# A change to a kernel

A Trainium2 kernel in raw Bass. Each change is traced through the code before it is run; then its result is given, and at the end why.

## The inputs

From the reference program:

~~~python
D_MODEL = 1024
BATCH = 1
SEQ = 1024
DEPTH = 2
N_MIXERS = 2
PLE_DIM = 256
EPS = 1e-6
NEG_BIG = -1e30
A_HEADS = 16
A_KV_HEADS = 4
A_GROUP = A_HEADS // A_KV_HEADS
A_HEAD_DIM = D_MODEL // A_HEADS
A_WIDTH = A_HEADS * A_HEAD_DIM
A_KV_WIDTH = A_KV_HEADS * A_HEAD_DIM
A_IN = A_WIDTH + 2 * A_KV_WIDTH + A_WIDTH
WINDOW = 128
BLOCK = 128
B_HEADS = 16
B_NOPE = 64
B_ROPE = 32
B_VDIM = 64
B_WIDTH = B_HEADS * B_VDIM
Q_LORA = 384
KV_LORA = 256
B_IN = Q_LORA + KV_LORA + B_ROPE + B_WIDTH
ROPE_THETA = 10000.0
Q_BLOCK = 128
N_A = (DEPTH + 1) // 2
N_B = DEPTH // 2
DEPTH_2 = 1
SSM_HEADDIM = 64
SSM_HEADS = 16
SSM_INNER = SSM_HEADS * SSM_HEADDIM
SSM_GROUPS = 2
SSM_HPG = SSM_HEADS // SSM_GROUPS
SSM_STATE = 64
CONV_K = 4
CHUNK = 128
CONV_DIM = SSM_INNER + 2 * SSM_GROUPS * SSM_STATE
ATT_HEADS = 8
ATT_HEADDIM = 128
ATT_INNER = ATT_HEADS * ATT_HEADDIM
N_BRANCHES = 2
IN_COLS = int(sum(IN_SPLITS))
_drawn_inputs = setup_inputs
def setup_inputs(seed=0):
    out = dict(first_inputs(seed))
    for name, value in second_inputs(seed + 1).items():
        if name != "x":
            out[name + "_2"] = value
    return out
def setup_inputs(seed=0):
    import zlib
    import numpy as np
    out = dict(_drawn_inputs(seed))
    spreads = {}
    factors = {'norm_g': 4.57,
     'a_sink': 45.376,
     'b_q_norm': 8.0,
     'b_kv_norm': 8.0,
     'ple_norm_g': 4.572,
     'b_ada_2': 7.773,
     'norm_w_2': 4.378,
     'conv_b_2': 25.476,
     'd_skip_2': 38.096,
     'ssm_norm_w_2': 6.324,
     'b_gate_2': 31.485}
    for name, (base, spread) in spreads.items():
        noise = np.random.default_rng([zlib.crc32(name.encode()), seed]).standard_normal(out[name].shape)
        drawn = base * np.exp(spread * noise) if base else spread * noise
        out[name] = __import__('jax').numpy.asarray(drawn.astype(out[name].dtype))
    for name, factor in factors.items():
        out[name] = (out[name] * factor).astype(out[name].dtype)
    return out
~~~

## The kernel

This version passes the check below. Parts that the changes do not touch are left out, as marked.

~~~python
from contextlib import ExitStack
import concourse.bass as bass
from concourse import mybir
F32 = mybir.dt.float32
F32R = mybir.dt.float32r
ALU = mybir.AluOpType
ACT = mybir.ActivationFunctionType
AX = mybir.AxisListType.X
P = 128
T = 1024
H = 512
EPS = 1e-6
# ... lines 13 to 18 left out
PLE_ORDER = [("gate", 0), ("ple", 0)] + [(nm, n) for n in range(1, 6) for nm in ("ple", "gate")] + [
# ... lines 20 to 23 left out
def weight_plan():
# ... lines 25 to 39 left out
    def ple(j):
# ... lines 41 to 45 left out
        for nm, n in PLE_ORDER:
# ... lines 47 to 72 left out
    W = "w_in_2"
# ... lines 74 to 83 left out
        for nm, c in (("fq", Q_ATT), ("fk", K_ATT), ("fv", V_ATT)):
            add(nm, W, None, 1024, (c + 128 * h, c + 128 * h + 128))
    for nm, n in GP_ORDER:
# ... lines 87 to 96 left out
VOFF = {}
_o = 0
for _n, _w in VECS:
    VOFF[_n] = _o
    _o += _w
NV = _o
class Flow:
    def __init__(self, nc, stack, table):
        self.nc, self.stack, self.table = nc, stack, table
        self.at, self.sems, self.count, self.owner, self.last, self.seen = {}, {}, {}, {}, {}, {}
# ... lines 107 to 111 left out
    def up(self, e, name, *key, by=1):
        what = name[2:] if name[:2] in ("a ", "b ", "c ") else name.split("/")[0]
        s = self.sem(what)
        assert self.owner.setdefault(what, id(e)) == id(e), name
        self.count[what] += by
        assert (name, *key) not in self.at, (name, *key)
        self.at[(name, *key)] = (what, self.count[what])
        self.last[id(e)] = (what, self.count[what])
        return s, by
    def landed(self, e, name, *key):
        return self.up(e, name, *key, by=16)
    def wait_ge(self, e, *event):
        if self.table is None:
            return
        name, value = self.table[event]
        if self.seen.get((id(e), name), 0) < value:
            self.seen[id(e), name] = value
            e.wait_ge(self.sem(name), value)
# ... lines 130 to 136 left out
        self.at[key] = self.last[id(e)]
def program(nc, io, table):
    xT, pT, wflat, wada, vecs, rows, cst, abias, tabs, out = io
    stack = ExitStack()
    with stack:
        on = Flow(nc, stack, table)
        pe, dv, ac, po, sp = nc.tensor, nc.vector, nc.scalar, nc.gpsimd, nc.sync
        PLAN = weight_plan()
        NW = len(PLAN)
        WOFF = [0]
        for it in PLAN:
            WOFF.append(WOFF[-1] + P * block_width(it))
        BLK = {}
        for i, it in enumerate(PLAN):
# ... lines 151 to 154 left out
        def at(off, shape, dt=F32):
            names[0] += 1
            return nc.alloc_sbuf_tensor_at(f"t{names[0]}", shape, dt, offset=off)
# ... lines 158 to 162 left out
        def sb(shape, dt=F32):
            cur[0] += size(shape)
            return at(cur[0] - size(shape), shape, dt)
# ... lines 166 to 174 left out
        ps = stack.enter_context(nc.psum_tensor("ps", [P, 8, H], F32))
# ... lines 176 to 183 left out
        idr = sb([P, P], F32R)
        mnr = sb([P, P], F32R)
        ones = sb([P, P])
        vec = sb([P, NV])
        row = sb([P, 16])
        eps = sb([P, 2])
        RA = sb([P, T])
        TMPO = cur[0]
# ... lines 192 to 197 stand in the diff
        YO = OO + 32768
        Uh, Ul = at(UO, [P, 8, T], F32R), at(UO + 32768, [P, 8, T], F32R)
        OG = at(OO, [P, 8, T])
        hT = at(YO, [P, 8, T])
        U2h, U2l = at(OO, [P, 8, T], F32R), at(YO + 32768, [P, 8, T], F32R)
        RC, RB = at(YO + 65536, [P, T]), at(229344 - 4096, [P, T])
        def v(name, k):
            return vec[:, VOFF[name] + k:VOFF[name] + k + 1]
# ... lines 206 to 213 left out
        freed = [[] for _ in range(8)]
        turn = {}
        def next_bank(*bs):
            turn[bs] = turn.get(bs, -1) + 1
            return bs[turn[bs] % len(bs)]
        def wait_bank(b):
# ... lines 220 to 226 stand in the diff
                if i >= 2:
                    on.wait_ge(sp, low(i - 2), i - 2)
                sp.dma_start(raw[i % 2][:, 0:n], wflat[WOFF[i]:WOFF[i] + P * n].rearrange("(p c) -> p c", p=P)) \
                    .then_inc(*on.landed(sp, f"w{i % 2}", i))
        def w_hi(i):
            if i < NW:
                n = block_width(PLAN[i])
# ... lines 234 to 237 left out
        def w_lo(e, i):
            if i < NW and e is (dv if low(i) == "wlo_dv" else po):
                n = block_width(PLAN[i])
                on.wait_ge(e, "whi", i)
                e.tensor_tensor(wlo[i % 2][:, 0:n], raw[i % 2][:, 0:n], whi[i % 2][:, 0:n], ALU.subtract) \
                    .then_inc(*on.up(e, low(i), i))
        def block(i):
            nk = PLAN[i][3] // P
            n = block_width(PLAN[i])
            return nk, n // nk, *(w[i % 2][:, 0:n].rearrange("p (k m) -> p k m", k=nk) for w in (whi, wlo))
        def mm(o, l, r, start, stop):
            return pe.matmul(o, l, r, start=start, stop=stop)
        def mm3(o, lh, ll, rh, rl, first, last):
# ... lines 251 to 269 stand in the diff
            for event in need:
                on.wait_ge(pe, *event)
            mm(ps[:, b, :], ones[:, :], acc[:, half(hf)], True, True).then_inc(*on.up(pe, "sums/tot", st, hf))
            freed[b] = [("ln", st, hf)]
        def rstd(st, hf, b, acc, n):
            on.wait_ge(ac, "sums/tot", st, hf)
# ... lines 276 to 281 stand in the diff
        def transpose4(o, src):
            for c in range(4):
                t = pe.transpose(o[:, c * P:(c + 1) * P], src[:, c * P:(c + 1) * P], ident)
            return t
        bank = {}
        mneg = tmp[0][:, 0:P]
        def setup():
            sp.dma_start(vec[:, :], vecs).then_inc(*on.landed(sp, "cst", 0))
            sp.dma_start(csb[:, :, :], cst[0:2].rearrange("a p n -> p a n")).then_inc(*on.landed(sp, "cst", 1))
            sp.dma_start(mneg, cst[2]).then_inc(*on.landed(sp, "cst", 2))
            sp.dma_start(row[:, :], rows[:, 576:592]).then_inc(*on.landed(sp, "cst", 3))
            w_load(0)
            w_load(1)
            for k in range(8):
                sp.dma_start(hT[:, k, :], xT[k * P:(k + 1) * P, :]).then_inc(*on.landed(sp, f"x{k}", "A"))
# ... lines 297 to 318 left out
        AV, AZ, AK, AQ = BLK["av"], BLK["az"], BLK["ak"], BLK["aq"]
# ... lines 320 to 371 left out
        def stage_a():
            turns = [(0, 0), (0, 1), (1, 0), (1, 1)]
            T_sq = tmps([((k, hf), ("acc", "A", k, hf)) for k in range(1, 8) for hf in range(2)])
# ... lines 375 to 377 left out
            def tensor():
                for k in range(8):
                    for j in range(2):
                        nk, m, wh, wl = block(AV[j])
# ... lines 382 to 393 left out
                order = [6, 7, 0, 1, 2, 3, 4, 5]
# ... lines 395 to 406 left out
            def scalar():
# ... lines 408 to 422 left out
                for kind, n in pieces:
                    for hf in range(2):
                        if hf:
                            w_hi({"k": AK, "q": AQ}[kind][n] + 2)
                        for q in turns[2 * hf:2 * hf + 2] if kind == "k" else ():
                            on.wait_ge(ac, "vT", *q)
                            on.wait_ge(ac, "acc", "A", 7, 1)
# ... lines 430 to 432 left out
            def vector():
                w_lo(dv, 0)
                w_lo(dv, 1)
                for k in range(8):
                    for hf in range(2):
                        x = hT[:, k, half(hf)]
                        on.wait_ge(dv, "uh", "A", k, hf)
                        dv.scalar_tensor_tensor(Ul[:, k, half(hf)], x, v("norm_g0", k), Uh[:, k, half(hf)], ALU.mult, ALU.subtract) \
                            .then_inc(*on.up(dv, "ul", "A", k, hf))
                        if k:
                            on.wait_ge(dv, "sq", "A", k, hf)
                            if k > 1:
# ... lines 445 to 456 stand in the diff
                            on.wait_ge(dv, "vh", *q)
                            to, src = turned(q, 1)
# ... lines 459 to 461 left out
            def gpsimd():
                for i in AV + [AK[0]] + AQ[0:2]:
                    w_lo(po, i + 2)
            def sync():
                for r in range(4):
                    on.wait_ge(sp, "acc", "A", 7, 1)
                    sp.dma_start(bia[:, r, :], abias[r]).then_inc(*on.landed(sp, f"ab{r}", 0))
# ... lines 469 to 487 left out
        for g in range(1, A_KV):
            A_SPLIT[8 * g - 3] = [("q", 2 * g, 0)]
            A_SPLIT[8 * g - 2] = [("k", g, 0)]
# ... lines 491 to 496 stand in the diff
            return lo_b, hi_b - lo_b + 1, (lo_b - b + 1) * P
        def stage_attn_a():
# ... lines 499 to 502 left out
            def block_done(i):
                return [{"z": AZ, "k": AK, "q": AQ}[kind][n] for kind, n, hf in A_BACK.get(i, ()) if hf]
            def tensor():
                for i in range(NA + 3):
# ... lines 507 to 513 left out
                    if 2 <= i < NA + 2:
                        turn_p(i - 2)
                    for kind, n, hf in A_BACK.get(i, ()):
# ... lines 517 to 522 stand in the diff
                lo_b, nb, c0 = around(i)
                nk = nb * P
                for n in range(2):
# ... lines 526 to 567 left out
            def scalar():
                def exps(i):
                    nk, S, M = around(i)[1] * P, sc[i % 3], sm[i % 3]
# ... lines 571 to 592 left out
                for i in range(NA + 3):
# ... lines 594 to 600 left out
                        out_low(i - 3)
                    for kind, n, hf in A_BACK.get(i - 1, ()):
                        if kind == "z":
# ... lines 604 to 610 stand in the diff
                        og_hi(k, 0)
                        og_hi(k, 1)
                on.ends(ac, "end attn A", "ac")
                for k, hf in og_order[12:]:
                    og_hi(k, hf)
                on.ends(ac, "end og A", "ac")
            def vector():
                def maximum(i, r):
                    g = i // 8
                    lo_b, nb, c0 = around(i)
                    nk, S, M = nb * P, sc[i % 3], sm[i % 3]
# ... lines 622 to 645 left out
                def inverse(i):
                    M = sm[i % 3]
# ... lines 648 to 693 left out
            def gpsimd():
                def normalized(i):
                    nk, S, M = around(i)[1] * P, sc[i % 3], sm[i % 3]
                    on.wait_ge(po, "a inv", i)
                    for r in range(4):
                        on.wait_ge(po, "a exp", i, r)
                        po.tensor_scalar(S[:, r, 0:nk], S[:, r, 0:nk], M[:, 20 + r:21 + r], 1.0, ALU.mult, ALU.mult).then_inc(*on.up(po, "a probs", i, r))
                def gated(i):
                    g = i // 8
                    on.wait_ge(po, "a sum", i)
                    on.wait_ge(po, "z", "A", 2 * g + 1, i % 8 // 4)
# ... lines 705 to 716 left out
                on.ends(po, "end attn A", "po")
                for k, hf in og_order[12:]:
                    og_lo(po, k, hf)
# ... lines 720 to 732 stand in the diff
                ac.activation(Uh[:, k, half(hf)], OG[:, k, half(hf)], ACT.Copy).then_inc(*on.up(ac, "uh", "O", k, hf))
            def og_lo(e, k, hf):
                name = low_of(og_order, k, hf)
                if e is (dv if name == "ul" else po):
                    on.wait_ge(e, "uh", "O", k, hf)
                    e.tensor_tensor(Ul[:, k, half(hf)], OG[:, k, half(hf)], Uh[:, k, half(hf)], ALU.subtract).then_inc(*on.up(e, name, "O", k, hf))
            tensor()
            scalar()
# ... lines 741 to 758 stand in the diff
                            w_lo(dv, blocks[n] + 2)
                        on.wait_ge(dv, "mm", blocks[n], hf)
                        on.wait_ge(dv, f"x{n}", st)
                        dv.tensor_tensor(h, ps[:, bank[blocks[n], hf], :], h, ALU.add).then_inc(*on.up(dv, "h", st, n, hf))
                        if n:
                            on.wait_ge(dv, "sq", st, n, hf)
                            if n > 1:
                                on.wait_ge(dv, "acc", st, n - 1, hf)
                            dv.tensor_tensor(RA[:, half(hf)], RA[:, half(hf)], T_sq[n, hf][0], ALU.add).then_inc(*on.up(dv, "acc", st, n, hf))
# ... lines 768 to 773 stand in the diff
                        h, to = hT[:, n, half(hf)], RA[:, half(hf)]
                        if hf:
                            w_hi(blocks[n] + 2)
                        on.wait_ge(ac, "h", st, n, hf)
# ... lines 778 to 783 left out
                        ac.activation(to, h, ACT.Square).then_inc(*on.up(ac, "sq", st, n, hf))
                        ac.activation(U2h[:, n, half(hf)], h, ACT.Identity, scale=v(gain, n)).then_inc(*on.up(ac, "uh", st, n, hf))
            def gpsimd():
                for i in blocks:
                    w_lo(po, i + 2)
            def sync():
                for k in range(8):
                    if k == 0:
                        for stage, of in hload[1]:
                            after(sp, stage, of=of)
# ... lines 794 to 810 stand in the diff
            GATE, PLE = BLK["gate"][8 * j:8 * j + 8], BLK["ple"][8 * j:8 * j + 8]
            blocks = [(nm, n, (GATE if nm == "gate" else PLE)[n]) for nm, n in PLE_ORDER]
            steps, rows_done, had = [], [], set()
            for nm, n, i in blocks:
                for hf in range(2):
                    done = ("gate" if nm == "ple" else "ple", n, hf) in had
# ... lines 817 to 821 left out
            for m in range(len(rows_done) + 1):
                if m < len(rows_done):
                    users.append((("gate", *rows_done[m]), ("h2", j, *rows_done[m])))
# ... lines 825 to 827 left out
                        users.append((("sq2", *rows_done[m - 1]), ("acc", "C", *rows_done[m - 1])))
            T_ = tmps(users)
# ... lines 830 to 874 stand in the diff
                        bank[i, hf] = lin(i, hf, next_bank(4, 5, 6, 7), Ph, Pl, need_p, [("gated", j, n, hf)])
                    if done and (n, hf) in firsts:
                        tbank[hf] = next_bank(4, 5, 6, 7)
                        total(st, hf, tbank[hf], RA, ("acc", st, 7, hf))
                on.ends(pe, "end ple", j, "pe")
            def vector():
                on.wait_ge(dv, "p_hi", j, 0)
                dv.tensor_tensor(Pl[:, 0, :], praw[0][:, :], Ph[:, 0, :], ALU.subtract).then_inc(*on.up(dv, "p_lo", j, 0))
# ... lines 883 to 890 stand in the diff
                        on.wait_ge(dv, "rstd", st, hf)
                        on.wait_ge(dv, *before)
                        dv.tensor_tensor(t, ps[:, bank[GATE[n], hf], :], RA[:, half(hf)], ALU.mult).then_inc(*on.up(dv, "gate scaled", j, n, hf))
                        on.wait_ge(dv, "gate", j, n, hf)
                        on.wait_ge(dv, "mm", PLE[n], hf)
# ... lines 896 to 903 stand in the diff
                if (n, hf) not in firsts:
                    on.wait_ge(dv, name, st_, n, hf)
                    earlier = [x for x in rows_done[:rows_done.index((n, hf))] if x[1] == hf and x not in firsts]
# ... lines 907 to 910 left out
            def read_on_vector(n, hf):
# ... lines 912 to 914 left out
                else:
                    on.wait_ge(dv, "uh", nxt, n, hf)
                    dv.scalar_tensor_tensor(Ul[:, n, half(hf)], hT[:, n, half(hf)], v("norm_g1", n), Uh[:, n, half(hf)], ALU.mult, ALU.subtract) \
                        .then_inc(*on.up(dv, "ul", nxt, n, hf))
# ... lines 919 to 936 left out
            def scalar():
# ... lines 938 to 940 left out
                for nm, n, i, hf, done, prev in steps:
                    if hf:
                        w_hi(i + 2)
                    if done:
# ... lines 945 to 948 left out
                        ac.activation(t, t, ACT.Sigmoid).then_inc(*on.up(ac, "gate", j, n, hf))
# ... lines 950 to 953 left out
            def gpsimd():
                on.wait_ge(po, "p_hi", j, 1)
                po.tensor_tensor(Pl[:, 1, :], praw[1][:, :], Ph[:, 1, :], ALU.subtract).then_inc(*on.up(po, "p_lo_po", j, 1))
                for nm, n, i, hf, done, _ in steps:
                    if hf:
                        w_lo(po, i + 2)
                    if done:
                        h = hT[:, n, half(hf)]
                        on.wait_ge(po, "gated", j, n, hf)
                        on.wait_ge(po, "uh", st, n, hf)
                        on.wait_ge(po, "ul", st, n, hf)
                        po.tensor_tensor(h, h, T_["gate", n, hf][0], ALU.add).then_inc(*on.up(po, "h2", j, n, hf))
                on.ends(po, "end ple", j, "po")
            def sync():
# ... lines 968 to 983 stand in the diff
                    on.wait_ge(sp, "h2", j, n, 0)
                    on.wait_ge(sp, "h2", j, n, 1)
                    sp.dma_start(hd[n], hT[:, n, :]).then_inc(*on.landed(sp, "hd", n))
# ... lines 987 to 1023 left out
        def stage_b():
# ... lines 1025 to 1029 left out
            T_sq = tmps([((w, k, hf), ("acc", w, k, hf)) for w, k, _ in lat if k for hf in range(2)])
# ... lines 1031 to 1034 left out
            every = tuple(range(8))
# ... lines 1036 to 1066 left out
                            dv.tensor_tensor(acc[:, half(hf)], acc[:, half(hf)], T_sq[w, k, hf][0], ALU.add).then_inc(*on.up(dv, "acc", w, k, hf))
# ... lines 1068 to 1134 left out
            def gpsimd():
# ... lines 1136 to 1142 left out
                for hf in range(2):
                    if hf:
                        w_lo(po, LR + 2)
                    k0 = [t[64:96, half(hf)] for t in Ks[0]]
# ... lines 1147 to 1439 left out
        def stage_split_b():
            order = [(k, hf) for hf in range(2) for k in range(8)]
            def ready(e, k, hf):
                after(e, "end attn B")
                on.wait_ge(e, "b og", 4 * (2 * k + 1) + 2 * hf + 1)
            for k, hf in order:
                ready(ac, k, hf)
                ac.activation(Uh[:, k, half(hf)], OG[:, k, half(hf)], ACT.Copy).then_inc(*on.up(ac, "uh", "P", k, hf))
            for e in (dv, po):
                after(e, "end attn B")
                for k, hf in order:
                    name = low_of(order, k, hf)
                    if e is (dv if name == "ul" else po):
                        on.wait_ge(e, "uh", "P", k, hf)
                        e.tensor_tensor(Ul[:, k, half(hf)], OG[:, k, half(hf)], Uh[:, k, half(hf)], ALU.subtract).then_inc(*on.up(e, name, "P", k, hf))
            on.ends(dv, "end og B", "dv")
            on.ends(ac, "end og B", "ac")
            on.ends(po, "end og B", "po")
            return order
# ... lines 1459 to 1465 stand in the diff
        BT, CT = X([P, T]), X([P, T])
        XDT = X([P, 8, H])
        BK = X([P, 8, P])
        CB = X([P, 8, P])
        PS = X([P, 8, H])
        MLO = OO + 32768 + 8192 + 16384 + 4096 + 4096 + 16384
# ... lines 1472 to 1480 left out
        every = tuple(range(8))
        need_c = lambda k, hf: [("uh", "C", k, hf), ("ul", "C", k, hf)]
        def stage_norm():
            rows_ = [(k, hf) for hf in range(2) for k in range(8)]
            T_ = tmps([((k, hf), ("ul", "C", k, hf)) for k, hf in rows_])
# ... lines 1486 to 1490 left out
            def vector():
# ... lines 1492 to 1506 left out
                for k in range(8):
                    for hf in range(2):
                        h = hT[:, k, half(hf)]
                        on.wait_ge(dv, "rstd", "D", hf)
                        dv.scalar_tensor_tensor(h, h, v("fng", k), RB[:, half(hf)], ALU.mult, ALU.mult).then_inc(*on.up(dv, "x2 out", k, hf))
            def low_part(k, hf):
                on.wait_ge(dv, "uh", "C", k, hf)
                dv.scalar_tensor_tensor(Ul[:, k, half(hf)], T_[k, hf][0], ada[:, k:k + 1], Uh[:, k, half(hf)], ALU.add, ALU.subtract) \
                    .then_inc(*on.up(dv, "ul", "C", k, hf))
            def scalar():
                for hf in range(2):
                    on.wait_ge(ac, "norm/both", hf)
                    ac.activation(RC[:, half(hf)], RC[:, half(hf)], ACT.Ln, bias=eps[:, 1:2], scale=1.0 / T).then_inc(*on.up(ac, "ln", "C", hf))
# ... lines 1520 to 1526 stand in the diff
                    ac.activation(Uh[:, k, half(hf)], T_[k, hf][0], ACT.Identity, bias=ada[:, k:k + 1]).then_inc(*on.up(ac, "uh", "C", k, hf))
                for hf in range(2):
# ... lines 1529 to 1532 left out
            def sync():
                for k in range(8):
                    on.wait_ge(sp, "x2 out", k, 1)
                    sp.dma_start(x2d[k], hT[:, k, :]).then_inc(*on.landed(sp, "x2d", k))
# ... lines 1537 to 1544 left out
        def stage_conv():
# ... lines 1546 to 1597 left out
            def softplus():
# ... lines 1599 to 1603 left out
                S, E, D, Q = s_[:, :], e_[:, :], d_[:, :], q_[:, :]
# ... lines 1605 to 1623 left out
            def sums():
                on.wait_ge(dv, "sums/cum")
                dv.tensor_scalar(nacs[:, :], ps[:, bank["cum"], 0:192], -1.0, None, ALU.mult).then_inc(*on.up(dv, "steps/cum out", 0))
                dv.tensor_copy(tot[:, :], ps[:, bank["cum"], 192:384]).then_inc(*on.up(dv, "steps/cum out", 1))
                on.wait_ge(dv, "steps/cum out", 1)
                dv.tensor_tensor(dec[:, :, :], tv[:, :, 0:16], nv[:, :, 0:16], ALU.add).then_inc(*on.up(dv, "steps/cum dec"))
                dv.memset(noff[:, 0, :], 0.0).then_inc(*on.up(dv, "steps/noff", 0))
                for c in range(1, 8):
                    on.wait_ge(dv, "steps/noff", c - 1)
                    dv.tensor_tensor(noff[:, c, :], noff[:, c - 1, :], tv[:, c - 1, 16:24], ALU.subtract).then_inc(*on.up(dv, "steps/noff", c))
# ... lines 1634 to 1927 left out
        Y = region(YO)
        YS = Y([P, 8, T], F32R), Y([P, 8, T], F32R)
        def stage_ssm_out():
# ... lines 1931 to 1936 stand in the diff
                for n in range(8):
                    for hf in range(2):
                        bank[GS[n], hf] = lin(GS[n], hf, next_bank(*every), Uh, Ul, need_c, [("gate s", n, hf)])
                        if n == 0:
                            bank["S", hf] = next_bank(*every)
# ... lines 1942 to 1947 stand in the diff
                    for k in range(8):
                        ac.activation(YS[0][:, k, half(hf)], XS[:, k, half(hf)], ACT.Identity, scale=v("ssn", k)).then_inc(*on.up(ac, "uh", "S", k, hf))
                for n in range(8):
                    for hf in range(2):
# ... lines 1952 to 1956 left out
                        ac.activation(to, ps[:, bank[GS[n], hf], :], ACT.Sigmoid, bias=bgn[:, n:n + 1]).then_inc(*on.up(ac, "gate s", n, hf))
# ... lines 1958 to 1961 left out
            def vector():
                for hf in range(2):
                    for k in range(8):
                        on.wait_ge(dv, "uh", "S", k, hf)
                        dv.scalar_tensor_tensor(YS[1][:, k, half(hf)], XS[:, k, half(hf)], v("ssn", k), YS[0][:, k, half(hf)], ALU.mult, ALU.subtract) \
                            .then_inc(*on.up(dv, "ul", "S", k, hf))
                for n in range(8):
                    for hf in range(2):
                        to = T_[n, hf][0]
# ... lines 1971 to 1976 stand in the diff
                    for hf in range(2):
                        if hf:
                            w_lo(po, GS[n] + 2)
                        to = T_[n, hf][0]
                        on.wait_ge(po, "gate s", n, hf)
                        on.wait_ge(po, "rstd", "S", hf)
                        po.tensor_tensor(to, to, RA[:, half(hf)], ALU.mult).then_inc(*on.up(po, "gate s normed", n, hf))
                    w_lo(po, PSM[n] + 2)
                on.ends(po, "end ssm", "po")
            def sync():
                for n in range(8):
                    w_load(GS[n] + 4)
                    for hf in range(2):
                        if hf:
# ... lines 1991 to 1996 stand in the diff
            gpsimd()
            sync()
        stage_ssm_out()
        Y = region(YO)
# ... lines 2001 to 2008 left out
        def stage_attn_c():
            FZ, FQ, FK, FV, GA = BLK["fz"], BLK["fq"], BLK["fk"], BLK["fv"], BLK["ga"]
# ... lines 2011 to 2047 left out
            def head(h, s, b):
                if parts[s]:
                    W, hf = parts[s]
                    frees = {id(FQ): [("fq_lo", h, hf)], id(FK): [("fk_lo", h, hf)], id(FV): [("vf", h, hf)]}[id(W)]
# ... lines 2052 to 2061 left out
            def scores(i):
                h, b = divmod(i, 8)
                s, w = h % 2, i % 2
                nk, qs = width(i), slice(b * P, b * P + P)
# ... lines 2066 to 2070 left out
                for c in range((nk + H - 1) // H):
                    k0, k1 = c * H, min(nk, c * H + H)
# ... lines 2073 to 2100 left out
            def scalar():
# ... lines 2102 to 2109 left out
                for i in range(NF + 4):
# ... lines 2111 to 2116 left out
                    if 1 <= i < NF + 1:
                        nk, S, c0 = width(i - 1), Pf[(i - 1) % 3], 4 * ((i - 1) % 4)
# ... lines 2119 to 2166 left out
            def vector():
# ... lines 2168 to 2171 left out
                for i in range(NF + 4):
# ... lines 2173 to 2183 left out
                    if i < NF:
                        h = i // 8
                        nk, S, c0, w = width(i), Pf[i % 3], 4 * (i % 4), i % 2
# ... lines 2187 to 2195 left out
                    if 1 <= i < NF + 1:
                        nk, S, c0 = width(i - 1), Pf[(i - 1) % 3], 4 * ((i - 1) % 4)
# ... lines 2198 to 2240 left out
        def stage_merge():
            GA, PA = BLK["ga"], BLK["pa"]
            order = [(k, hf) for hf in range(2) for k in range(8)]
# ... lines 2244 to 2354 left out
        def stage_end():
            CO = BLK["co"]
            T_sq = tmps([((n, hf), ("acc", "E", n, hf)) for n in range(1, 8) for hf in range(2)])
            def tensor():
                for n in range(8):
                    for hf in range(2):
                        mid = (lambda: first_total(0)) if (n, hf) == (7, 1) else None
# ... lines 2362 to 2378 left out
                            dv.tensor_tensor(RA[:, half(hf)], RA[:, half(hf)], T_sq[n, hf][0], ALU.add).then_inc(*on.up(dv, "acc", "E", n, hf))
# ... lines 2380 to 2422 left out
def build(nc, xT, pT, wflat, wada, vecs, rows, cst, abias, tabs, out):
    aps = (xT, pT, wflat, wada, vecs, rows, cst, abias, tabs)
    draft = type(nc)("TRN2", target_bir_lowering=False, num_devices=1)
    io = [draft.dram_tensor(f"in_{n}", a.shape, F32, kind="ExternalInput").ap() for n, a in enumerate(aps)]
    io.append(draft.dram_tensor("out0", out.shape, F32, kind="ExternalOutput").ap())
# ... lines 2428 to 2477 left out
~~~

## The check

Each version is built for the chip and then run in the instruction-level simulator with its race detector on. The run must end, and the outputs must be finite and agree with the reference within bounds. A version can fail by a data race, a semaphore race, a deadlock, NaN or inf, wrong values, a read of memory that it has not written, or a refusal by the build. The simulator fills memory that was never written with NaN and refuses most reads of bytes that still belong to an earlier tile.

## Change 1, to the kernel above

~~~diff
--- before.py
+++ after.py
@@ -192,6 +192,7 @@
         tmp = [sb([P, H]) for _ in range(4)]
         ada = sb([P, 24])
         gsc = sb([P, 8])
+        cs = sb([P, 8])
         bgn = vec[:, VOFF["bg"]:VOFF["bg"] + 16]
         UO = cur[0]
         OO = UO + 65536
@@ -220,7 +221,7 @@
             for event in freed[b]:
                 on.wait_ge(pe, *event)
         def low(i):
-            return "wlo_dv" if i < 2 or PLAN[i][0] in ("ple", "gate") else "wlo_po"
+            return "wlo_dv" if i < 4 or PLAN[i][0] in ("ple", "gate") else "wlo_po"
         def w_load(i):
             if i < NW:
                 n = block_width(PLAN[i])
@@ -251,19 +252,21 @@
             mm(o, lh, rh, first, False)
             mm(o, lh, rl, False, False)
             return mm(o, ll, rh, False, last)
-        def lin(i, hf, b, hi, lo, need, frees, mid=None):
+        def lin(i, hf, b, hi, lo, need, frees, mid=None, k0=0, k1=None):
             nk, m, wh, wl = block(i)
             on.wait_ge(pe, "whi", i)
             on.wait_ge(pe, low(i), i)
-            wait_bank(b)
-            for k in range(nk):
+            if k0 == 0:
+                wait_bank(b)
+            for k in range(k0, nk if k1 is None else k1):
                 for event in need(k, hf):
                     on.wait_ge(pe, *event)
                 if mid is not None and k == 5:
                     mid()
                 t = mm3(ps[0:m, b, :], wh[:, k, :], wl[:, k, :], hi[:, k, half(hf)], lo[:, k, half(hf)], k == 0, k == nk - 1)
-            t.then_inc(*on.up(pe, "mm", i, hf))
-            freed[b] = list(frees)
+            if k1 is None:
+                t.then_inc(*on.up(pe, "mm", i, hf))
+                freed[b] = list(frees)
             return b
         def total(st, hf, b, acc, *need):
             wait_bank(b)
@@ -276,6 +279,41 @@
             ac.activation(acc[:, half(hf)], ps[:, b, :], ACT.Ln, bias=eps[:, 0:1], scale=1.0 / n).then_inc(*on.up(ac, "ln", st, hf))
             on.wait_ge(ac, "ln", st, hf)
             ac.activation(acc[:, half(hf)], acc[:, half(hf)], ACT.Exp, scale=-0.5).then_inc(*on.up(ac, "rstd", st, hf))
+        def modulation(p, adr, acc):
+            def load(k):
+                for x in range(2):
+                    if k >= len(adr):
+                        on.wait_ge(sp, "adm", p, k - len(adr), x)
+                    c = 2 * p + x
+                    sp.dma_start(adr[k % len(adr)][:, x, :], wada[k * P:(k + 1) * P, c * H:(c + 1) * H]).then_inc(*on.landed(sp, f"ada{2 * (k % 3) + x}", p, k))
+            def step(k):
+                for x in range(2):
+                    on.wait_ge(dv, f"ada{2 * (k % 3) + x}", p, k)
+                    if k == 0:
+                        on.wait_ge(dv, "cs")
+                        dv.tensor_scalar(acc[:, x, :], adr[0][:, x, :], cs[:, 0:1], None, ALU.mult).then_inc(*on.up(dv, "adm", p, k, x))
+                    else:
+                        on.wait_ge(dv, "adm", p, k - 1, x)
+                        dv.scalar_tensor_tensor(acc[:, x, :], adr[k % len(adr)][:, x, :], cs[:, k:k + 1], acc[:, x, :], ALU.mult, ALU.add) \
+                            .then_inc(*on.up(dv, "adm", p, k, x))
+            def sums(b):
+                bank["ada", p] = b
+                wait_bank(b)
+                on.wait_ge(pe, "adm", p, 7, 1)
+                for n in range(8):
+                    t = mm(ps[:, b, n:n + 1], acc[:, n // 4, (n % 4) * P:(n % 4 + 1) * P], ones[:, 0:1], True, True)
+                t.then_inc(*on.up(pe, "sums/ada", p))
+                freed[b] = [("ada", p)]
+            def sums_out():
+                on.wait_ge(dv, "sums/ada", p)
+                to = ada[:, 8 * p:8 * p + 8]
+                dv.tensor_tensor(to, ps[:, bank["ada", p], 0:8], vec[:, VOFF["bada"] + 8 * p:VOFF["bada"] + 8 * p + 8], ALU.add).then_inc(*on.up(dv, "ada", p))
+                if p == 1:
+                    on.wait_ge(dv, "ada", 1)
+                    dv.scalar_tensor_tensor(gsc[:, :], to, 1.0, vec[:, VOFF["nw2"]:VOFF["nw2"] + 8], ALU.add, ALU.mult).then_inc(*on.up(dv, "ada", "n"))
+                    on.wait_ge(dv, "ada", "n")
+                    dv.tensor_tensor(gsc[:, :], gsc[:, :], vec[:, VOFF["fng"]:VOFF["fng"] + 8], ALU.mult).then_inc(*on.up(dv, "ada", "g"))
+            return load, step, sums, sums_out
         def after(e, *stage, of=("pe", "dv", "ac", "po")):
             for who in of:
                 on.wait_ge(e, *stage, who)
@@ -445,12 +483,15 @@
                                 on.wait_ge(dv, "acc", "A", k - 1, hf)
                             dv.tensor_tensor(RA[:, half(hf)], RA[:, half(hf)], T_sq[k, hf][0], ALU.add).then_inc(*on.up(dv, "acc", "A", k, hf))
                 for j in range(2):
+                    if j:
+                        w_lo(dv, AV[0] + 2)
                     for hf in range(2):
                         on.wait_ge(dv, "mm", AV[j], hf)
                         on.wait_ge(dv, "rstd", "A", hf)
                         to, before = T_v[j, hf]
                         on.wait_ge(dv, *before)
                         dv.tensor_tensor(to, ps[:, bank[AV[j], hf], :], RA[:, half(hf)], ALU.mult).then_inc(*on.up(dv, "vs", j, hf))
+                w_lo(dv, AV[1] + 2)
                 for kind, n in pieces:
                     for hf in range(2):
                         for q in turns[2 * hf:2 * hf + 2] if kind == "k" else ():
@@ -491,6 +532,13 @@
             A_SPLIT[8 * g - 1] = [("q", 2 * g + 1, 0)]
             A_SPLIT[8 * g] = [("q", 2 * g, 1), ("k", g, 1)]
             A_SPLIT[8 * g + 1] = [("q", 2 * g + 1, 1)]
+        AO = BLK["ao"]
+        A_TAIL = {31: [(0, 0, 0, 2)], 32: [(0, 0, 2, 3), (0, 1, 0, 3)], 33: [(0, 0, 3, 4), (0, 1, 3, 4), (1, 0, 0, 4)],
+                  34: [(0, 0, 4, 5), (0, 1, 4, 5), (1, 0, 4, 5), (1, 1, 0, 5)]}
+        og_order = [(k, hf) for k in range(6) for hf in range(2)] + [(6, 0), (7, 0), (6, 1), (7, 1)]
+        def low_of(order, k, hf):
+            return "ul_po" if order.index((k, hf)) % 3 == 2 else "ul"
+        need_og = lambda k, hf: [("uh", "O", k, hf), (low_of(og_order, k, hf), "O", k, hf)]
         def around(i):
             b = i % 8
             lo_b, hi_b = max(b - 1, 0), min(b + 1, 7)
@@ -517,6 +565,8 @@
                         project_a(kind, n, hf, 5)
                     if i == 27:
                         on.ends(pe, "U free", "pe")
+                    for x, hf, k0, k1 in A_TAIL.get(i, ()):
+                        lin(AO[x], hf, (5, 2, 3, 4)[2 * x + hf], Uh, Ul, need_og, [], None, k0, k1)
                 on.ends(pe, "end attn A", "pe")
             def scores(i, r):
                 g, b = divmod(i, 8)
@@ -604,7 +654,7 @@
                             on.wait_ge(ac, "zs", "A", n, hf)
                             ac.activation(OG[:, n, half(hf)], OG[:, n, half(hf)], ACT.Silu).then_inc(*on.up(ac, "z", "A", n, hf))
                             if (n, hf) == (0, 0):
-                                ac.activation(gsc[:, :], vec[:, VOFF["c"]:VOFF["c"] + 8], ACT.Silu).then_inc(*on.up(ac, "cs"))
+                                ac.activation(cs[:, :], vec[:, VOFF["c"]:VOFF["c"] + 8], ACT.Silu).then_inc(*on.up(ac, "cs"))
                     if 2 <= i < NA + 2:
                         pt_hi(i - 2)
                     for k in og_parts(i):
@@ -720,13 +770,13 @@
                 on.ends(po, "end og A", "po")
             def sync():
                 for i in range(NA):
-                    for j in block_done(i):
-                        w_load(j + 4)
                     if i % 8 == 7 and i + 1 < NA:
                         g = (i + 1) // 8
                         for r in range(4):
                             on.wait_ge(sp, "a max", i, r)
                             sp.dma_start(bia[:, r, :], abias[4 * g + r]).then_inc(*on.landed(sp, f"ab{r}", g))
+                    for j in block_done(i):
+                        w_load(j + 4)
             def og_hi(k, hf):
                 on.wait_ge(ac, "U free", "pe")
                 on.wait_ge(ac, "a og_po", 8 * (k // 2) + 4 * hf + 3)
@@ -741,18 +791,22 @@
             vector()
             gpsimd()
             sync()
-        og_order = [(k, hf) for k in range(6) for hf in range(2)] + [(6, 0), (7, 0), (6, 1), (7, 1)]
-        def low_of(order, k, hf):
-            return "ul_po" if order.index((k, hf)) % 3 == 2 else "ul"
         stage_attn_a()
-        def stage_out(st, blocks, need, gain, hload, may_write):
+        def stage_out(st, blocks, need, gain, hload, may_write, third, begun):
+            ada_load, ada_step, ada_sums, ada_out = modulation(
+                third, [at(OO + 20480 + 4096 * x, [P, 2, H]) for x in range(3)], at(YO + 32768 + 28672, [P, 2, H]))
             T_sq = tmps([((n, hf), ("acc", st, n, hf)) for n in range(1, 8) for hf in range(2)])
             def tensor():
                 for n in range(8):
                     for hf in range(2):
-                        bank[blocks[n], hf] = lin(blocks[n], hf, next_bank(0, 1, 2, 3), Uh, Ul, need, [("h", st, n, hf)])
+                        b, k0 = (begun[n, hf], 5) if (n, hf) in begun else (next_bank(0, 1, 2, 3), 0)
+                        bank[blocks[n], hf] = lin(blocks[n], hf, b, Uh, Ul, need, [("h", st, n, hf)], None, k0)
+                    if n == 5:
+                        ada_sums(6)
             def vector():
                 for n in range(8):
+                    if n == 7:
+                        ada_out()
                     for hf in range(2):
                         h = hT[:, n, half(hf)]
                         if hf:
@@ -768,6 +822,8 @@
                         on.wait_ge(dv, "uh", st, n, hf)
                         dv.scalar_tensor_tensor(U2l[:, n, half(hf)], h, v(gain, n), U2h[:, n, half(hf)], ALU.mult, ALU.subtract) \
                             .then_inc(*on.up(dv, "ul", st, n, hf))
+                        if 1 <= n < 5:
+                            ada_step(2 * n - 2 + hf)
             def scalar():
                 for n in range(8):
                     for hf in range(2):
@@ -794,17 +850,23 @@
                         for event in hload[2]:
                             on.wait_ge(sp, *event)
                     sp.dma_start(hT[:, k, :], hload[0](k)).then_inc(*on.landed(sp, f"x{k}", st))
-                for i in blocks:
+                for stage, of in may_write:
+                    after(sp, stage, of=of)
+                for k in range(3):
+                    ada_load(k)
+                for n, i in enumerate(blocks):
                     w_load(i + 4)
+                    for k in {1: (3, 4), 2: (5, 6), 3: (7,)}.get(n, ()):
+                        ada_load(k)
             sync()
             tensor()
             scalar()
             vector()
             gpsimd()
         ALL = ("pe", "dv", "ac", "po")
-        stage_out("G0", BLK["ao"], lambda k, hf: [("uh", "O", k, hf), (low_of(og_order, k, hf), "O", k, hf)], "pn0",
+        stage_out("G0", AO, need_og, "pn0",
                   (lambda k: xT[k * P:(k + 1) * P, :], [("end attn A", ALL)], []),
-                  [("end attn A", ALL), ("end og A", ("dv", "ac", "po"))])
+                  [("end attn A", ALL), ("end og A", ("dv", "ac", "po"))], 0, {(0, 0): 5, (0, 1): 2, (1, 0): 3, (1, 1): 4})
         def stage_ple(j, st, nxt):
             Ph, Pl = at(UO + 24576, [P, 2, T], F32R), at(UO + 57344, [P, 2, T], F32R)
             praw = [at(UO + 49152 + 4096 * k, [P, T]) for k in range(2)]
@@ -830,45 +892,8 @@
             need_u = lambda k, hf: [("uh", st, k, hf), ("ul", st, k, hf)]
             need_p = lambda k, hf: [("p_hi", j, k), ("p_lo" if k == 0 else "p_lo_po", j, k)]
             tbank = {}
-            ada_at = {("gate", n): n for n in range(6)} | {("ple", 6): 6, ("ple", 7): 7} if j else {}
-            adacc = at(UO, [P, 3072])
-            adr = [at(UO + 12288 + 2048 * c, [P, H]) for c in range(6)]
-            def ada_sums():
-                b = bank["ada"] = next_bank(4, 5, 6, 7)
-                wait_bank(b)
-                for c in range(6):
-                    on.wait_ge(pe, "adm", 7, c)
-                for n in range(24):
-                    t = mm(ps[:, b, n:n + 1], adacc[:, n * P:(n + 1) * P], ones[:, 0:1], True, True)
-                t.then_inc(*on.up(pe, "sums/ada"))
-                freed[b] = [("ada",)]
-            def ada_step(k, hf):
-                for c in range(3 * hf, 3 * hf + 3):
-                    to = adacc[:, c * H:(c + 1) * H]
-                    on.wait_ge(dv, f"ada{c}", k)
-                    if k == 0:
-                        on.wait_ge(dv, "cs")
-                        dv.tensor_scalar(to, adr[c][:, :], gsc[:, 0:1], None, ALU.mult).then_inc(*on.up(dv, "adm", k, c))
-                    else:
-                        on.wait_ge(dv, "adm", k - 1, c)
-                        dv.scalar_tensor_tensor(to, adr[c][:, :], gsc[:, k:k + 1], to, ALU.mult, ALU.add).then_inc(*on.up(dv, "adm", k, c))
-            def ada_out():
-                on.wait_ge(dv, "sums/ada")
-                dv.tensor_tensor(ada[:, :], ps[:, bank["ada"], 0:24], vec[:, VOFF["bada"]:VOFF["bada"] + 24], ALU.add).then_inc(*on.up(dv, "ada"))
-                on.wait_ge(dv, "ada")
-                dv.scalar_tensor_tensor(gsc[:, :], ada[:, 8:16], 1.0, vec[:, VOFF["nw2"]:VOFF["nw2"] + 8], ALU.add, ALU.mult) \
-                    .then_inc(*on.up(dv, "ada", 1))
-                on.wait_ge(dv, "ada", 1)
-                dv.tensor_tensor(gsc[:, :], gsc[:, :], vec[:, VOFF["fng"]:VOFF["fng"] + 8], ALU.mult).then_inc(*on.up(dv, "ada", 2))
-            def ada_load(k, hf):
-                for c in range(3 * hf, 3 * hf + 3):
-                    if k:
-                        on.wait_ge(sp, "adm", k - 1, c)
-                    sp.dma_start(adr[c][:, :], wada[k * P:(k + 1) * P, c * H:(c + 1) * H]).then_inc(*on.landed(sp, f"ada{c}", k))
             def tensor():
                 for nm, n, i, hf, done, _ in steps:
-                    if j and (nm, n, hf) == ("gate", 7, 0):
-                        ada_sums()
                     if nm == "gate":
                         bank[i, hf] = lin(i, hf, next_bank(0, 1, 2, 3), U2h, U2l, need_u, [("gate scaled", j, n, hf)])
                     else:
@@ -883,8 +908,6 @@
                 for nm, n, i, hf, done, prev in steps:
                     if hf:
                         w_lo(dv, i + 2)
-                    if j and (nm, n, hf) == ("gate", 7, 0):
-                        ada_out()
                     if done:
                         t, before = T_["gate", n, hf]
                         on.wait_ge(dv, "mm", GATE[n], hf)
@@ -896,8 +919,6 @@
                         dv.tensor_tensor(t, ps[:, bank[PLE[n], hf], :], t, ALU.mult).then_inc(*on.up(dv, "gated", j, n, hf))
                         if prev:
                             read_on_vector(*prev)
-                    if (nm, n) in ada_at:
-                        ada_step(ada_at[nm, n], hf)
                 read_on_vector(*rows_done[-1])
                 on.ends(dv, "end ple", j, "dv")
             def add_squares(name, st_, acc, n, hf):
@@ -968,16 +989,11 @@
                 for k in range(2):
                     on.wait_ge(sp, "mm", GATE[0] - 1, 1)
                     sp.dma_start(praw[k][:, :], pT[j, k * P:(k + 1) * P, :]).then_inc(*on.landed(sp, f"p{k}", j))
-                if j:
-                    for hf in range(2):
-                        ada_load(0, hf)
                 for nm, n, i, hf, done, prev in steps:
                     if hf:
                         w_load(i + 4)
                     if done and prev:
                         store(*prev)
-                    if ada_at.get((nm, n), 7) < 7:
-                        ada_load(ada_at[nm, n] + 1, hf)
                 store(*rows_done[-1])
             def store(n, hf):
                 if j == 0 and hf == 1:
@@ -1459,7 +1475,7 @@
         order_b = stage_split_b()
         stage_out("G1", BLK["bo"], lambda k, hf: [("uh", "P", k, hf), (low_of(order_b, k, hf), "P", k, hf)], "pn1",
                   (lambda k: hd[k], [("end attn B", ALL)], [("hd", 7)]),
-                  [("end attn B", ALL), ("end og B", ("dv", "ac", "po"))])
+                  [("end attn B", ALL), ("end og B", ("dv", "ac", "po"))], 1, {})
         stage_ple(1, "G1", "D")
         X = region(OO)
         XS = X([P, 8, T])
@@ -1520,7 +1536,7 @@
                 for hf in range(2):
                     on.wait_ge(ac, "ln", "C", hf)
                     ac.activation(RC[:, half(hf)], RC[:, half(hf)], ACT.Exp, scale=-0.5).then_inc(*on.up(ac, "rstd", "C", hf))
-                on.wait_ge(ac, "ada")
+                on.wait_ge(ac, "ada", 0)
                 for k, hf in rows_:
                     on.wait_ge(ac, "norm/h", k, hf)
                     on.wait_ge(ac, "end ple", 1, "pe")
@@ -1931,6 +1947,7 @@
             GS, PSM = BLK["gs"], BLK["ps"]
             T_ = tmps([((n, hf), (f"md{(2 * n + hf) % 4}", n, hf)) for n in range(8) for hf in range(2)])
             need_y = lambda k, hf: [("uh", "S", k, hf), ("ul", "S", k, hf)]
+            ada_load, ada_step, ada_sums, ada_out = modulation(2, [at(OO + 4096 * x, [P, 2, H]) for x in range(3)], at(OO + 16384, [P, 2, H]))
             for e, others in ((dv, ("pe", "ac", "po")), (ac, ("pe", "dv", "po")), (po, ("pe", "dv", "ac")), (sp, ALL)):
                 after(e, "end ssd", of=others)
             def tensor():
@@ -1942,6 +1959,8 @@
                             total("S", hf, bank["S", hf], RA, ("acc", "S", 7, hf))
                     for hf in range(2):
                         bank[PSM[n], hf] = lin(PSM[n], hf, next_bank(*every), *YS, need_y, [("ssm", n, hf)])
+                    if n == 5:
+                        ada_sums(next_bank(*every))
                 on.ends(pe, "end ssm", "pe")
             def scalar():
                 for hf in range(2):
@@ -1971,6 +1990,10 @@
                         on.wait_ge(dv, "mm", PSM[n], hf)
                         on.wait_ge(dv, "gate s normed", n, hf)
                         dv.tensor_tensor(to, ps[:, bank[PSM[n], hf], :], to, ALU.mult).then_inc(*on.up(dv, "ssm", n, hf))
+                        if 1 <= n < 5:
+                            ada_step(2 * n - 2 + hf)
+                    if n == 6:
+                        ada_out()
                 on.ends(dv, "end ssm", "dv")
             def gpsimd():
                 for n in range(8):
@@ -1991,6 +2014,12 @@
                             w_load(PSM[n] + 4)
                         on.wait_ge(sp, "ssm", n, hf)
                         sp.dma_start(md[n, :, half(hf)], T_[n, hf][0]).then_inc(*on.landed(sp, f"md{(2 * n + hf) % 4}", n, hf))
+                        if n in (1, 2, 3) and 2 * n + 1 + hf < 8:
+                            ada_load(2 * n + 1 + hf)
+                    if n == 0:
+                        on.wait_ge(sp, "ul", "S", 7, 1)
+                        for k in range(3):
+                            ada_load(k)
             tensor()
             scalar()
             vector()
~~~

### Trace

1. Hunks in order.
- New `cs`, [P,8], 32 bytes, allocated before `UO`; everything based on `UO` moves up 32 bytes.
- `low(i)`: weight blocks 2 and 3 move to `wlo_dv`.
- `lin` gains `k0`, `k1`: partial accumulation without an increment.
- `modulation`: `ada0..5`, `adm`, `sums`, `ada` semaphores; `acc`, `adr`, `ada`, `gsc`.
- Stage A: vector takes `w_lo` of blocks 2 and 3.
- Attention A: `A_TAIL` starts the `ao` product in banks 5, 2, 3, 4; `og_order`, `low_of` move up; Silu goes to `cs`; sync puts bias loads before weight loads.
- `stage_out`: modulation `third` 0 or 1, bank 6, scratch at OO+20480 and YO+61440.
- `stage_ple` loses the old modulation; `stage_norm` waits `"ada", 0`.
- `stage_ssm_out`: third 2, scratch at OO and OO+16384.

2. `cs`. Written by `ac.activation(cs[:, :], ..., ACT.Silu)` with event `"cs"`, read after `on.wait_ge(dv, "cs")` at k = 0 of third 0; vector is past that wait for thirds 1 and 2. `gsc` is no longer a holder of silu(c), so writing it in third 1 does not spoil third 2. Growth is 32 bytes; `RB` is fixed at 229344 - 4096 and the region totals above `UO` cannot be formed from the printed lines.

3. Stage A. Does any engine still skip or double block 2? `w_lo` runs only if `e` matches `low(i)`, so gpsimd's `w_lo(po, 2)` and `w_lo(po, 3)` become empty and vector's calls take over. `w_load(4)` waits `low(2)`, which now names `wlo_dv`, consistently. wlo[0] was read by block 0; vector waits `whi` 2 after `mm` of block 0 in its j = 0 trip. Could vector wait at j = 1 for a `whi` 2 that scalar emits only after `vs` of j = 1? Scalar's lines there are left out. On the printed side `vs` (0, 0) and (0, 1) precede the wait, so a scalar loop per j would satisfy it. This stays a small residue.

4. `lin` and `A_TAIL`. Ranges for (0,0): 0-2, 2-3, 3-4, 4-5; (0,1): 0-3, 3-4, 4-5; (1,0): 0-4, 4-5; (1,1): 0-5. `begun` resumes all four at k0 = 5 up to nk = 8, so each of k = 0..7 is added once. `start` is set only at k == 0, in four different banks, so the Trainium skill's warning that a first matmul clears the written-bits of its whole bank does not cross groups. Only the last call increments `mm`, and only then is `freed` replaced.
The wait on the bank is taken at k0 = 0 only. Does attention reuse bank 2, 3 or 4 at i = 33 or 34? The bank choices of scores and transposes are left out. Bank 5 is the projection bank, and projections are over by i = 27 (`U free`).

5. Operands of the tail. `need_og(k, hf)` waits both `uh` and the low part for each k. At i = 34 the largest k is 4; its OG needs `a og_po` up to 16+4+3 = 23, finished iterations earlier. `og_parts` is left out, but `og_order[:12]` (k < 6) is issued inside the loop. Blocks AO[0], AO[1] follow the attention blocks in the weight ring, and `whi` AO[2] cannot overwrite AO[0]'s slot before `mm` AO[0].
The event `end attn A pe` is `last[pe]`, which no longer covers all tail matmuls. What do its waiters write? hT, RA, RB, the `tmp` tiles, U2h, U2l and the adr scratch: none lies in Uh, Ul or the weights, and the tail banks are protected by `mm`. That closes it.

6. Banks in `stage_out` G0. From n = 2 on, `next_bank(0, 1, 2, 3)` may give 2 or 3; by then `lin` for (0,1) and (1,0) has set `freed` to their `h` events, so the tensor queue waits. Bank 6 for `ada_sums(6)`: before it, `on.wait_ge(pe, "adm", p, 7, 1)`; vector issued that after `uh` (4,1), so both PSUM readers are past attention. The eight one-column matmuls with start set clear bits, not data, so the columns survive.

7. Scratch against U2h and U2l. adr slots are OO+20480, +24576, +28672: exactly U2h rows 5, 6, 7. acc at YO+61440 is U2l row 7. Is U2h row 5 written while adr is live? Steps 0..7 run at (1,0)..(4,1); scalar writes row 5 after `h` (5,0), which vector issues after step 7 on its FIFO. The last loads, k = 5, 6, 7, were consumed by those steps. U2l row 7 is written at n = 7, after `ada_out()` waited `sums/ada`, so the tensor engine has read acc. Loads start after `may_write`, hence after OG's last readers; vector's first acc write follows the landed event. Closed.

8. Sync order in `stage_out`. First trip: k = 0..2 before `w_load(AO[4])`; the earlier attention loads `j + 4` already cover AO[0..3]. At n = 1, loads 3, 4 wait `adm` 0, 1 from vector's (1,0), (1,1). At n = 2, loads 5, 6 wait steps 2, 3 at (2,0), (2,1), whose data (slots 2, 0) was requested earlier. At n = 3, load 7 waits step 4 at (3,0). The weight load before it waits on low block AO[5], which needs `mm` AO[3] and, through scalar's wait for `h` (3,0), the steps up to 3, whose loads were issued earlier. No cycle.
Slot semaphore `ada{2*(k%3)+x}`: load k waits `adm` k-3, which waited for the previous 16, so two DMAs never share one in flight. A later third starts after vector's end events, which covers k = 5..7 of the previous third.

9. Removed modulation and `stage_norm`. The old block's `adm`, `ada` and bank use go with it. `ada` counts are now 1 (third 0), 2, 3, 4 (third 1, `n`, `g`), 5 (third 2). Scalar reads `ada[:, k]` for k < 8, written by third 0, under `"ada", 0`. gsc gets its two later writes with a wait between each. The vector lines of `stage_norm` that use gsc are left out; a wait there by the old key `"ada", 2` would now name a much later event. No printed line shows one.

10. `stage_ssm_out`. adr OO..OO+12287 and acc OO+16384 overlay XS. Sync waits `"ul", "S", 7, 1`, the last vector read of XS in hf-outer order; scalar's reads precede it through `uh`. Loads: 0..2 after n = 0; 3 at (1,0) waits step 0, issued after `ssm` (1,0); middle trip (2,0) loads 5 after step 2; (3,0) loads 7 after step 4; at (3,1) the index is 8 and is skipped. Steps 5, 6, 7 at (3,1), (4,0), (4,1) have data.
The sum bank b is followed by eight allocations in n = 6 and 7, so the last, (PSM[7], 1), takes b again and waits `("ada", 2)`. Vector emits that after n = 6, which needs only `mm` up to PSM[6]. No cycle.

11. Attention sync reorder: at i = 7, 15, 23 bias loads wait `a max` i from vector, then weights follow. Those weights lie four blocks ahead, so the scores of i are not waiting on them.

12. Weighing. Every printed producer and consumer closes; residues are the unseen bank choices at i = 32..34, scalar's order in stage A and the gsc wait. The riskiest new access is the adr scratch over U2h rows 5..7; it closes with scalar's `on.wait_ge(ac, "h", st, n, hf)` at n = 5. The forecast is that the version passes.

Verdict before the run: it passes the check (chance of passing: 77 in 100).

### Result

The version passed the check. It also gave the right result on a Trainium2 chip.

## Why change 1 passed

A near version failed with a semaphore race:

~~~text
SemaphoreRace: DVE (I-5419) waits for semaphore $155 s_ada0 >= 16, which can be met by SP (I-4907) (incremented it to 16) and also by SP (I-4911) (incremented it to 48): on hardware the wait may pass after either.
~~~

From that version to this one:

~~~diff
--- before.py
+++ after.py
@@ -286,8 +286,8 @@
                         on.wait_ge(sp, "adm", p, k - len(adr), x)
                     c = 2 * p + x
-                    sp.dma_start(adr[k % len(adr)][:, x, :], wada[k * P:(k + 1) * P, c * H:(c + 1) * H]).then_inc(*on.landed(sp, f"ada{x}", p, k))
+                    sp.dma_start(adr[k % len(adr)][:, x, :], wada[k * P:(k + 1) * P, c * H:(c + 1) * H]).then_inc(*on.landed(sp, f"ada{2 * (k % 3) + x}", p, k))
             def step(k):
                 for x in range(2):
-                    on.wait_ge(dv, f"ada{x}", p, k)
+                    on.wait_ge(dv, f"ada{2 * (k % 3) + x}", p, k)
                     if k == 0:
                         on.wait_ge(dv, "cs")
@@ -1948,5 +1948,5 @@
             T_ = tmps([((n, hf), (f"md{(2 * n + hf) % 4}", n, hf)) for n in range(8) for hf in range(2)])
             need_y = lambda k, hf: [("uh", "S", k, hf), ("ul", "S", k, hf)]
-            ada_load, ada_step, ada_sums, ada_out = modulation(2, [at(OO + 4096 * x, [P, 2, H]) for x in range(4)], at(OO + 16384, [P, 2, H]))
+            ada_load, ada_step, ada_sums, ada_out = modulation(2, [at(OO + 4096 * x, [P, 2, H]) for x in range(3)], at(OO + 16384, [P, 2, H]))
             for e, others in ((dv, ("pe", "ac", "po")), (ac, ("pe", "dv", "po")), (po, ("pe", "dv", "ac")), (sp, ALL)):
                 after(e, "end ssd", of=others)
@@ -2015,9 +2015,9 @@
                         on.wait_ge(sp, "ssm", n, hf)
                         sp.dma_start(md[n, :, half(hf)], T_[n, hf][0]).then_inc(*on.landed(sp, f"md{(2 * n + hf) % 4}", n, hf))
-                        if n in (1, 2):
-                            ada_load(2 * n + 2 + hf)
+                        if n in (1, 2, 3) and 2 * n + 1 + hf < 8:
+                            ada_load(2 * n + 1 + hf)
                     if n == 0:
                         on.wait_ge(sp, "ul", "S", 7, 1)
-                        for k in range(4):
+                        for k in range(3):
                             ada_load(k)
             tensor()
~~~

The easiest place to break is the semaphore on which `step(k)` waits for its slot.

`ada_load` runs for k = 0, 1, 2 before any step, so three transfers for one x can be in flight. With `f"ada{x}"` they would count 16, 32 and 48 on one semaphore. The message says just that: DVE waits for `s_ada0 >= 16`, which one SP increment to 16 and another to 48 can both meet. Those are likely loads 0 and 2 of third 0.

The page on DMA gives the rule: when two DMAs in flight share a semaphore, a wait that counts only the earlier one is not safe, because its count can be filled by engines of the later one.

The passing line `landed(sp, f"ada{2 * (k % 3) + x}", p, k)` gives each slot and half its own. Before reuse, `on.wait_ge(sp, "adm", p, k - len(adr), x)` waits for the step that consumed load k - 3, so load k finds its semaphore quiet.

That needs `len(adr)` to be at most 3. With `range(4)` scratch slots in `stage_ssm_out`, load 3 would have shared `ada0` with load 0 unordered (not run), so the slots became three and `2 * n + 1 + hf` follows. The near version's effect on a chip was not run.

The trace in hindsight. Step 8 decided it: load k waits for `adm` k-3, which had waited for that semaphore's previous 16, so "two DMAs never share one in flight". Step 12 still ranked the scratch over U2h first, where the near version shows the semaphore index was the sharper risk.

Steps 3, 4, 5 and 9 rested partly on left-out lines: scalar's order in stage A, the bank choices at i = 32 to 34, the `og_parts` order and the wait on `gsc`. Step 2 also left the space total open. The simulator pass settles these doubts for that check: no hang, bank race or space refusal appeared. The chip run gave the right result, which does not prove every ordering on hardware.

To carry over. When several prefetching DMAs rotate over buffers, check that the semaphore index rotates with the slot, and that each reuse of a semaphore is ordered after the wait on its previous load, or after that load has landed; where the semaphore modulus is smaller than the slot count, the wait for the slot's reuse does not give that order and another wait must.
